# A change to a kernel

A Trainium2 kernel in Tile for eight cores. Each change is traced through the code before it is run; then its result is given, and at the end why.

## The inputs

From the reference program:

~~~python
D_MODEL = 2048
BATCH = 1
SEQ = 512
DEPTH = 1
D_MIX = D_MODEL
NSA_WIDTH = D_MIX // 2
NSA_HEAD_DIM = 64
NSA_HEADS = NSA_WIDTH // NSA_HEAD_DIM
NSA_KV_HEADS = 4
NSA_GROUP = NSA_HEADS // NSA_KV_HEADS
NSA_KV_WIDTH = NSA_KV_HEADS * NSA_HEAD_DIM
CMP_BLOCK = 32
CMP_STRIDE = 16
CMP_HIDDEN = 4 * NSA_HEAD_DIM
SEL_BLOCK = 64
SEL_TOP = 8
SEL_BONUS = 1.0e4
WINDOW = 512
Q_BLOCK = 128
HGRN_WIDTH = D_MIX - NSA_WIDTH
HGRN_HEAD_DIM = 128
HGRN_HEADS = HGRN_WIDTH // HGRN_HEAD_DIM
HGRN_CHUNK = 64
EPS = 1e-6
NEG_INF = -1e30
IN_SPLITS = [NSA_WIDTH] + [NSA_KV_WIDTH] * 6 + [3 * NSA_HEADS, NSA_WIDTH] + [HGRN_WIDTH] * 4
D_IN = sum(IN_SPLITS)
kernel_name = "hymba_nsa_hgrn2_layer"
_drawn_inputs = setup_float32
def setup_float32(seed: int = 0) -> dict:
    key = jax.random.key(0)
    ks = jax.random.split(key, 16)
    nrm = lambda k, shape, s: jax.random.normal(k, shape, dtype=jnp.float32) * s
    gain = lambda k, shape: 1.0 + nrm(k, shape, 0.02)
    return {
        "x": nrm(ks[0], (BATCH, SEQ, D_MODEL), 1.0),
        "norm_in": gain(ks[1], (DEPTH, D_MODEL)),
        "w_in": nrm(ks[2], (DEPTH, D_MODEL, D_IN), D_MODEL ** -0.5),
        "cmp_pe_k": nrm(ks[3], (DEPTH, CMP_BLOCK, NSA_HEAD_DIM), 0.1),
        "cmp_w1_k": nrm(ks[4], (DEPTH, CMP_BLOCK * NSA_HEAD_DIM, CMP_HIDDEN), (CMP_BLOCK * NSA_HEAD_DIM) ** -0.5),
        "cmp_w2_k": nrm(ks[5], (DEPTH, CMP_HIDDEN, NSA_HEAD_DIM), CMP_HIDDEN ** -0.5),
        "cmp_pe_v": nrm(ks[6], (DEPTH, CMP_BLOCK, NSA_HEAD_DIM), 0.1),
        "cmp_w1_v": nrm(ks[7], (DEPTH, CMP_BLOCK * NSA_HEAD_DIM, CMP_HIDDEN), (CMP_BLOCK * NSA_HEAD_DIM) ** -0.5),
        "cmp_w2_v": nrm(ks[8], (DEPTH, CMP_HIDDEN, NSA_HEAD_DIM), CMP_HIDDEN ** -0.5),
        "lower_bounds": nrm(ks[9], (DEPTH + 1, HGRN_WIDTH), 0.1),
        "nsa_out_norm": gain(ks[10], (DEPTH, NSA_WIDTH)),
        "hgrn_out_norm": gain(ks[11], (DEPTH, HGRN_WIDTH)),
        "w_out": nrm(ks[12], (DEPTH, D_MIX, D_MODEL), D_MIX ** -0.5),
        "final_norm": gain(ks[13], (D_MODEL,)),
    }
def setup_float32(seed=0):
    import zlib
    import numpy as np
    out = dict(_drawn_inputs(seed))
    spreads = {}
    factors = {'norm_in': 2.769,
     'cmp_pe_k': 8.0,
     'nsa_out_norm': 32.608,
     'hgrn_out_norm': 31.459,
     'final_norm': 7.692,
     'cmp_pe_v': 4.57}
    for name, (base, spread) in spreads.items():
        noise = np.random.default_rng([zlib.crc32(name.encode()), seed]).standard_normal(out[name].shape)
        drawn = base * np.exp(spread * noise) if base else spread * noise
        out[name] = __import__('jax').numpy.asarray(drawn.astype(out[name].dtype))
    for name, factor in factors.items():
        out[name] = (out[name] * factor).astype(out[name].dtype)
    return out
def setup_inputs():
    return {k: jnp.asarray(v).astype(jnp.bfloat16) for k, v in setup_float32(0).items()}
~~~

## The kernel

This version passes the check below. Parts that the changes do not touch are left out, as marked.

~~~python
import numpy as np
import ml_dtypes
import concourse.bass as bass
from concourse import mybir
BF = mybir.dt.bfloat16
F32 = mybir.dt.float32
ACT = mybir.ActivationFunctionType
ALU = mybir.AluOpType
AX = mybir.AxisListType
S = 512
D = 2048
NT = 4
NK = 16
NEG = -1e30
EPS = 1e-6
def input_shard_spec():
    return {}
def _consts():
    p = np.arange(128)[:, None]
    f = np.arange(128)[None, :]
    ident = (p == f).astype(np.float32)
    m1 = np.where(f > p, NEG, 0.0)
# ... lines 23 to 34 left out
    for l in range(7):
        L = 1 << l
# ... lines 37 to 57 left out
def _slopes():
    s = (2.0 ** (-8.0 * np.arange(1, 17) / 16)).astype(np.float32)
    hi = s.astype(ml_dtypes.bfloat16)
    lo = (s - hi.astype(np.float32)).astype(ml_dtypes.bfloat16)
    out = np.zeros((8, NT, 2, 32), ml_dtypes.bfloat16)
    for c in range(8):
        for h in range(2):
            out[c, :, h, 0] = hi[2 * c + h]
            out[c, :, h, 1] = lo[2 * c + h]
    return out.reshape(8, NT * 64)
def kernel(tc, ins, outs):
    nc = tc.nc
    pid = nc.sync.partition_id()
    grp = pid // 2
    apid = nc.scalar.partition_id()
    sp = nc.sync
    aq = nc.scalar
    w_in = ins["w_in"][0]
    GRP = [list(range(8))]
    idn, cpk = _consts()
# ... lines 78 to 81 left out
    with tc.sbuf_pool(name="sb", bufs=1) as sb, tc.sbuf_pool(name="wk", bufs=3) as wk, \
            tc.psum_pool(name="ps", bufs=1) as ps:
        NB = {"mm": 3, "st": 2, "ob": 2, "pm": 1}
        def bank(tag="mm", dt=F32):
            return ps.tile([128, 512 if dt == F32 else 1024], dt, name=tag, tag=tag, bufs=NB[tag])
        mhalf = sb.tile([128, 8], F32, name="mhalf")
        nc.gpsimd.memset(mhalf[:], -0.5)
        def rpow(dst, src):
            nc.gpsimd.tensor_tensor(dst, src, mhalf[:, 0:src.shape[1]], op=ALU.pow)
        identt = sb.tile([128, 128], BF, name="identt")
        ident = identt[:]
        sp.dma_start(out=ident, in_=idram[:, :])
        rows = sb.tile([128, 128], BF, name="rows")
        nc.vector.memset(rows[:], 0.0)
        grow = sb.tile([128, 128], BF, name="grow")
        nc.vector.memset(grow[:], 0.0)
        sp.dma_start(out=grow[0:16, :], in_=ins["norm_in"][0].rearrange("(k p) -> k p", p=128))
        aq.dma_start(out=rows[32:48, :], in_=ins["cmp_pe_k"][0].rearrange("(j h) d -> j (h d)", h=2))
        aq.dma_start(out=rows[64:80, :], in_=ins["cmp_pe_v"][0].rearrange("(j h) d -> j (h d)", h=2))
        aq.dma_start(out=rows[96:98, :], in_=ins["lower_bounds"][:, bass.ds(apid * 128, 128)])
        aq.dma_start(out=rows[98:99, :], in_=ins["nsa_out_norm"][:, bass.ds(apid * 128, 128)])
        aq.dma_start(out=rows[99:100, :], in_=ins["hgrn_out_norm"][:, bass.ds(apid * 128, 128)])
        xtt = sb.tile([128, NT * 8 * 258], BF, name="xtt", tag="xt")
        xt = xtt[:, 0:NT * D].rearrange("p (i d) -> p i d", i=NT)
        x2 = ins["x"][0].rearrange("(i p) d -> p i d", p=128)
        def wload(tile, c0, off, n):
            sp.dma_start(out=tile[:, :, c0:c0 + n],
                         in_=w_in[:, bass.ds(off, n)].rearrange("(k p) c -> p k c", p=128))
        wT1 = sb.tile([128, NK, 128], BF, name="wT1")
        wT2 = sb.tile([128, NK, 128], BF, name="wT2")
        wT3 = sb.tile([128, NK, 128], BF, name="wT3")
        wT4 = sb.tile([128, NK, 128], BF, name="wT4")
        wT5 = sb.tile([128, NK, 128], BF, name="wT5")
        wN1 = sb.tile([128, NK, 262], BF, name="wN1")
        wN2 = sb.tile([128, NK, 256], BF, name="wN2")
        for i in range(2):
            sp.dma_start(out=xt[:, i, :], in_=x2[:, i, :])
        wload(wT5, 0, pid * 128 + 4656, 128)
        for i in range(2, NT):
            sp.dma_start(out=xt[:, i, :], in_=x2[:, i, :])
        wload(wT2, 0, grp * 64 + 1536, 64)
        wload(wT2, 64, grp * 64 + 2048, 64)
        wload(wT3, 0, pid * 128, 128)
        maug = sb.tile([128, NT, 64], BF, name="maug")
        sp.dma_start(out=maug[:].rearrange("p i c -> p (i c)"), in_=sdram[bass.ds(pid, 1), :].to_broadcast([128, NT * 64]))
        maug4 = maug[:].rearrange("p i (h c) -> p i h c", h=2)
        kaug = [sb.tile([128, 512], BF, name=f"kaug{b}") for b in range(2)]
        kcaug = sb.tile([128, 128], BF, name="kcaug")
        nc.gpsimd.memset(kcaug[0:64, :], 0.0)
        sp.dma_start(out=kaug[0][64:72, :], in_=adram[:, 0:512])
        sp.dma_start(out=kaug[1][64:72, :], in_=adram[:, 512:1024])
        sp.dma_start(out=kcaug[64:72, :], in_=adram[:, 1024:1152])
        cp = sb.tile([128, 128 * 2 + 128 + 512 + 1024], BF, name="cp")
        sp.dma_start(out=cp[:, 0:896], in_=cdram[:, 0:896])
        wload(wT4, 0, pid * 128 + 3632, 128)
        wload(wT1, 0, grp * 64 + 1024, 64)
        wload(wT1, 64, grp * 64 + 1280, 64)
        m1 = cp[:, 0:128]
        m2 = cp[:, 128:256]
        mc1 = cp[:, 256:384].rearrange("p (i n) -> p i n", i=NT)
        mc2 = cp[:, 384:896]
        hm = cp[:, 896:1920].rearrange("p (l t) -> p l t", l=8)
        wload(wN1, 0, grp * 64 + 1792, 64)
        wload(wN1, 64, grp * 64 + 2304, 64)
        wload(wN1, 128, pid * 6 + 2560, 6)
        wload(wN1, 134, pid * 128 + 2608, 128)
        sp.dma_start(out=cp[:, 896:1920], in_=cdram[:, 896:1920])
        w1 = sb.tile([128, 2, NK, 256], BF, name="w1", tag="w1")
        sp.dma_start(out=w1[:, 0], in_=ins["cmp_w1_k"][0].rearrange("(k p) c -> p k c", p=128))
        sp.dma_start(out=w1[:, 1], in_=ins["cmp_w1_v"][0].rearrange("(k p) c -> p k c", p=128))
        w2 = sb.tile([128, 2, 128], BF, name="w2")
        sp.dma_start(out=w2[:, :, 0:64], in_=ins["cmp_w2_k"][0].rearrange("(k p) c -> p k c", p=128))
        sp.dma_start(out=w2[:, :, 64:128], in_=ins["cmp_w2_v"][0].rearrange("(k p) c -> p k c", p=128))
        wload(wN2, 0, pid * 128 + 5680, 128)
        wload(wN2, 128, pid * 128 + 6704, 128)
        wo = sb.tile([128, NK, 256], BF, name="wo")
        wod = ins["w_out"][0].rearrange("(a r p) c -> p r a c", a=2, p=128)
        wo4 = wo[:].rearrange("p (r a) c -> p r a c", a=2)
        for a in range(2):
            sp.dma_start(out=wo4[:, :, a, :], in_=wod[:, :, a, bass.ds(pid * 256, 256)])
        xres = sb.tile([128, NT, 256], BF, name="xres")
        sp.dma_start(out=xres[:], in_=x2[:, :, bass.ds(pid * 256, 256)])
        fbc = sb.tile([128, 256], BF, name="fbc")
        sp.dma_start(out=fbc[:], in_=ins["final_norm"][None, bass.ds(pid * 256, 256)].to_broadcast([128, 256]))
        pg = bank("ob", BF)
        nc.tensor.transpose(pg[:, 0:128], grow[:], ident)
        gcol = sb.tile([128, 16, 1], F32, name="gcol")
        nc.vector.tensor_copy(gcol[:, :, 0], pg[:, 0:16])
        pr = bank("pm", BF)
        nc.tensor.transpose(pr[:, 0:128], rows[:], ident)
        cols = sb.tile([128, 128], BF, name="cols")
        nc.vector.tensor_copy(cols[:], pr[:, 0:128])
        dl = sb.tile([128, 1], F32, name="dl")
        nc.vector.tensor_tensor(dl[:], cols[:, 96:97], cols[:, 97:98], op=ALU.subtract)
        ogn = sb.tile([128, 2], F32, name="ogn")
        nc.vector.tensor_copy(ogn[:], cols[:, 98:100])
        thl = sb.tile([128, 1], F32, name="thl")
        nc.scalar.activation(thl[:], dl[:], ACT.Tanh, scale=0.5)
        fB = sb.tile([128, 1], F32, name="fB")
        fA = sb.tile([128, 1], F32, name="fA")
        fnB = sb.tile([128, 1], F32, name="fnB")
        nc.vector.tensor_scalar(fB[:], thl[:], -0.25, 0.25, op0=ALU.mult, op1=ALU.add)
        nc.vector.tensor_scalar(fA[:], fB[:], -1.0, 1.0, op0=ALU.mult, op1=ALU.add)
        nc.vector.tensor_scalar(fnB[:], fB[:], -1.0, None, op0=ALU.mult)
        hT = sb.tile([128, NK, S], BF, name="hT", tag="hT")
        bf_ = bank()
        ss2 = sb.tile([128, NT, 2], F32, name="ss2")
        def transpose_x(i):
            ti = slice(i * 128, (i + 1) * 128)
            for g in range(2):
                pt = bank("st" if g else "mm", BF)
                for k in range(8):
                    kk = 8 * g + k
                    nc.tensor.transpose(pt[:, k * 128:(k + 1) * 128], xt[:, i, kk * 128:(kk + 1) * 128], ident)
                nd = 4 if g else 8
                nc.vector.tensor_tensor(hT[:, 8 * g:8 * g + nd, ti], pt[:, 0:nd * 128].rearrange("p (k t) -> p k t", t=128),
                                        gcol[:, 8 * g:8 * g + nd, :].to_broadcast([128, nd, 128]), op=ALU.mult)
                for k in range(nd, 8):
                    nc.scalar.activation(hT[:, 8 * g + k, ti], pt[:, k * 128:(k + 1) * 128], ACT.Copy,
                                         scale=gcol[:, 8 * g + k, :])
        def squares(i):
            for g in range(2):
                jk = wk.tile([128, 1024], BF, name="junk", tag="junk" if i < 3 else "junkv", bufs=2 if i < 3 else 1)
                xs = xt[:, i, g * 1024:(g + 1) * 1024]
                if i < 3:
                    nc.scalar.activation(jk[:], xs, ACT.Square, accum_out=ss2[:, i, g:g + 1])
                else:
                    nc.vector.scalar_tensor_tensor(jk[:], xs, 1.0, xs, op0=ALU.mult, op1=ALU.mult,
                                                   accum_out=ss2[:, i, g:g + 1])
        def first(i):
            ti = slice(i * 128, (i + 1) * 128)
            for k in range(NK):
                nc.tensor.matmul(bf_[:, ti], lhsT=wT5[:, k, :], rhs=hT[:, k, ti], start=(k == 0), stop=(k == NK - 1))
        ss = sb.tile([128, NT], F32, name="ss")
        rstd = sb.tile([128, NT], F32, name="rstd")
        nrA = sb.tile([128, NT, 3], F32, name="nrA")
        hrstd = sb.tile([128, NT], F32, name="hrstd")
        rh = sb.tile([128, 2, NT], BF, name="rh")
        rbc = sb.tile([128, S], F32, name="rbc")
        def statistics():
            nc.vector.tensor_tensor(ss[:], ss2[:, :, 0], ss2[:, :, 1], op=ALU.add)
            nc.vector.tensor_scalar(rstd[:], ss[:], 1.0 / D, EPS, op0=ALU.mult, op1=ALU.add)
            for q, w in enumerate((4.0 / 64, 4.0 / 128, 4.0 * EPS)):
                nc.vector.tensor_scalar(nrA[:, :, q], rstd[:], w, None, op0=ALU.mult)
            yield
            rpow(rstd[:], rstd[:])
            yield
            nc.vector.tensor_scalar(hrstd[:], rstd[:], 0.5, None, op0=ALU.mult)
            nc.vector.tensor_copy(rh[:, 0, :], rstd[:])
            nc.vector.tensor_tensor(rh[:, 1, :], rstd[:], rh[:, 0, :], op=ALU.subtract)
            yield
        def broadcast_rstd():
            rb = bank("pm")
            for i in range(NT):
                for q in range(2):
                    nc.tensor.matmul(rb[:, i * 128:(i + 1) * 128], lhsT=rh[:, q, i:i + 1].to_broadcast([128, 128]),
                                     rhs=ident, start=(q == 0), stop=(q == 1))
            yield
            nc.vector.tensor_copy(rbc[:], rb[:])
            yield
        def projT(w, evac):
            b = bank()
            for k in range(NK):
                nc.tensor.matmul(b[:], lhsT=w[:, k, :], rhs=hT[:, k, :], start=(k == 0), stop=(k == NK - 1))
                if k % 4 == 3:
                    yield
            yield from evac(b)
        Ks, Qs = [], []
        for l in range(9):
            kb = sb.tile([128, S], BF, name=f"kb{l}")
            qb = sb.tile([128, S], BF, name=f"qb{l}")
            if 0 < l < 7:
                nc.gpsimd.memset(kb[:], 0.0)
            if l < 7:
                nc.gpsimd.memset(qb[:], 0.0)
            Ks.append(kb)
            Qs.append(qb)
        fz = sb.tile([128, S], F32, name="fz")
        th = sb.tile([128, S], F32, name="th")
        ff = sb.tile([128, S], F32, name="ff")
        KS = sb.tile([128, S], F32, name="KS")
        qh = sb.tile([128, S], F32, name="qh")
        QP = sb.tile([128, S], F32, name="QP")
        qhb = sb.tile([128, S], BF, name="qhb")
        def evac_f():
            nc.vector.tensor_tensor(fz[:], bf_[:], rbc[:], op=ALU.mult)
            yield
            nc.scalar.activation(th[:], fz[:], ACT.Tanh, scale=0.5)
            yield
            nc.vector.tensor_scalar(ff[:], th[:], fB[:], fA[:], op0=ALU.mult, op1=ALU.add)
            yield
        def evac_ks():
            nc.gpsimd.tensor_scalar(KS[:], th[:], fnB[:], fB[:], op0=ALU.mult, op1=ALU.add)
            yield
        def evac_q(b):
            nc.vector.tensor_tensor(qh[:], b[:], rbc[:], op=ALU.mult)
            yield
            nc.vector.tensor_tensor(QP[:], qh[:], ff[:], op=ALU.mult)
            yield
        def evac_qhb():
            nc.scalar.activation(qhb[:], qh[:], ACT.Copy)
            yield
        def evac_k(b):
            for a in range(2):
                nc.vector.tensor_tensor(kaug[a][0:64, :], b[64 * a:64 * a + 64, :], rbc[64 * a:64 * a + 64, :], op=ALU.mult)
            yield
        qaug = [sb.tile([128, S], BF, name=f"qaug{h}") for h in range(2)]
        def evac_qa(b):
            for h in range(2):
                nc.vector.scalar_tensor_tensor(qaug[h][0:64, :], b[64 * h:64 * h + 64, :], 0.125,
                                               rbc[64 * h:64 * h + 64, :], op0=ALU.mult, op1=ALU.mult)
            yield
        def augrows(nr, i0, i1):
            pm = bank("pm", BF)
            for i in range(i0, i1):
                nc.tensor.transpose(pm[0:64, i * 128:(i + 1) * 128], maug[:, i, :], ident)
            yield
            for h in range(2):
                nc.vector.tensor_copy(qaug[h][64:64 + nr, i0 * 128:i1 * 128], pm[32 * h:32 * h + nr, i0 * 128:i1 * 128])
            yield
        kcB = [sb.tile([128, 264], BF, name=f"kcB{b}") for b in range(2)]
        kcA = [sb.tile([128, 256], BF, name=f"kcA{b}") for b in range(2)]
        for a in range(2):
            nc.gpsimd.tensor_copy(kcA[a][:, 248:256], cols[:, 32 + 32 * a:40 + 32 * a])
            nc.gpsimd.tensor_copy(kcB[a][:, 256:264], cols[:, 40 + 32 * a:48 + 32 * a])
        def evac_c(b):
            for a in range(2):
                src = b[64 * a:64 * a + 64, :].rearrange("p (s e) -> p e s", e=2)
                r = rbc[64 * a:64 * a + 64, :].rearrange("p (s e) -> p e s", e=2)
                for e in range(2):
                    nc.vector.tensor_tensor(kcB[a][64 * e:64 * e + 64, 0:256], src[:, e, :], r[:, e, :], op=ALU.mult)
                nc.vector.tensor_copy(kcA[a][:, 0:248], kcB[a][:, 0:248])
            yield
        Tl = [ff]
        def halves(l):
            L = 1 << l
            return [t[:].rearrange("p (b h t) -> p b h t", h=2, t=L) for t in (QP, KS, Qs[l], Ks[l])]
        def double_q(l):
            q3, _, qd, _ = halves(l)
            nc.scalar.activation(qd[:, :, 1, :], q3[:, :, 1, :], ACT.Copy)
            yield
            if l < 8:
                nb = S // (2 << l)
                t3 = Tl[l][:, 0:2 * nb].rearrange("p (b h) -> p b h", h=2)
                nc.vector.tensor_tensor(q3[:, :, 1, :], q3[:, :, 1, :], t3[:, :, 0:1].to_broadcast([128, nb, 1 << l]), op=ALU.mult)
                T2 = sb.tile([128, nb], F32, name=f"T{l}")
                nc.vector.tensor_tensor(T2[:], t3[:, :, 0], t3[:, :, 1], op=ALU.mult)
                Tl.append(T2)
                yield
        def double_k(l):
            _, k3, _, kd = halves(l)
            if l == 0:
                nc.scalar.activation(Ks[0][:], KS[:], ACT.Copy)
            else:
                nc.scalar.activation(kd[:, :, 0, :], k3[:, :, 0, :], ACT.Copy)
            yield
            if l < 8:
                nb = S // (2 << l)
                t3 = Tl[l][:, 0:2 * nb].rearrange("p (b h) -> p b h", h=2)
                nc.gpsimd.tensor_tensor(k3[:, :, 0, :], k3[:, :, 0, :], t3[:, :, 1:2].to_broadcast([128, nb, 1 << l]), op=ALU.mult)
                yield
        nm = sb.tile([128, NT, 2, 3], F32, name="nm")
        def rowmax(i, h, a):
            ti = slice(i * 128, (i + 1) * 128)
            n = (i + 1) * 128
            lg = bank("st")
            nc.tensor.matmul(lg[:, 0:n], lhsT=qaug[h][0:66, ti], rhs=kaug[a][0:66, 0:n], start=True, stop=False)
            nc.tensor.matmul(lg[:, i * 128:n], lhsT=ident, rhs=m1, start=False, stop=True)
            yield
            nc.vector.tensor_reduce(nm[:, i, h, a:a + 1], lg[:, 0:n], axis=AX.X, op=ALU.max)
            yield
        A7, A8, AM = {}, {}, {}
        def cross7(c):
            bk = bank("st")
            nc.tensor.matmul(bk[:, 0:128], lhsT=Ks[7][:, (c - 1) * 128:c * 128], rhs=Qs[7][:, c * 128:(c + 1) * 128], start=True, stop=True)
            A7[c] = sb.tile([128, 128], BF, name=f"a7{c}")
            yield
            nc.scalar.activation(A7[c][:], bk[:, 0:128], ACT.Copy)
            yield
        def cross8(s):
            bk = bank("st")
            nc.tensor.matmul(bk[:, 0:256], lhsT=Ks[8][:, s * 128:(s + 1) * 128], rhs=Qs[8][:, 256:512], start=True, stop=True)
            A8[s] = sb.tile([128, 256], BF, name=f"a8{s}")
            yield
            nc.scalar.activation(A8[s][:], bk[:, 0:256], ACT.Copy)
            yield
        def within(c, g):
            cs = slice(c * 128, (c + 1) * 128)
            if g == 0:
                AM[c] = sb.tile([128, 8, 128], BF, name=f"am{c}")
            bk = bank("st")
            for l4 in range(4):
                l = g * 4 + l4
                kk = Ks[0] if l == 7 else Ks[l]
                qq = qhb if l == 7 else Qs[l]
                nc.tensor.matmul(bk[:, l4 * 128:(l4 + 1) * 128], lhsT=kk[:, cs], rhs=qq[:, cs], start=True, stop=True)
            yield
            nc.vector.tensor_tensor(AM[c][:, g * 4:(g + 1) * 4, :], bk[:].rearrange("p (l t) -> p l t", l=4),
                                    hm[:, g * 4:(g + 1) * 4, :], op=ALU.mult)
            yield
        hids = []
        def compress(a, hh):
            if not hids:
                hids.append(bank("ob"))
            hid = hids[0]
            o = (a * 2 + hh) * 32
            for j in range(NK):
                src = kcA if j < 8 else kcB
                nc.tensor.matmul(hid[:, o:o + 32], lhsT=w1[:, a, j, hh * 128:(hh + 1) * 128],
                                 rhs=src[a][:, j:j + 249:8], start=(j == 0), stop=(j == NK - 1))
            yield
        def gelu():
            hb = sb.tile([128, 4, 1], F32, name="hb")
            hid3 = hids[0][:, 0:128].rearrange("p (a n) -> p a n", a=4)
            nc.vector.tensor_copy(hb[:], hid3[:, :, 31:32])
            u = sb.tile([128, 4, 31], F32, name="u")
            nc.vector.tensor_tensor(u[:], hid3[:, :, 0:31], hb[:].to_broadcast([128, 4, 31]), op=ALU.add)
            u2 = sb.tile([128, 4, 31], F32, name="u2")
            nc.vector.tensor_tensor(u2[:], u[:], u[:], op=ALU.mult)
            nc.vector.tensor_scalar(u2[:], u2[:], 0.044715, 1.0, op0=ALU.mult, op1=ALU.add)
            nc.vector.tensor_tensor(u2[:], u2[:], u[:], op=ALU.mult)
            yield
            nc.scalar.activation(u2[:], u2[:], ACT.Tanh, scale=0.7978845608028654)
            yield
            nc.vector.scalar_tensor_tensor(ge[:, :, 0:31], u2[:], 1.0, u[:], op0=ALU.add, op1=ALU.mult)
            yield
        ge = sb.tile([128, 4, 128], BF, name="ge")
        nc.gpsimd.memset(ge[:], 0.0)
        vcaug = sb.tile([128, 65], BF, name="vcaug")
        nc.gpsimd.memset(vcaug[:, 64:65], 1.0)
        def kvcompressed():
            kcp = bank("pm")
            for hh in range(2):
                nc.tensor.matmul(kcp[:, 0:31], lhsT=w2[:, hh, :], rhs=ge[:, hh, 0:31], start=(hh == 0), stop=(hh == 1))
            for hh in range(2):
                nc.tensor.matmul(kcp[:, 64:128], lhsT=ge[:, 2 + hh, :], rhs=w2[:, hh, 64:128], start=(hh == 0), stop=(hh == 1))
            yield
            nc.vector.tensor_scalar(kcaug[0:64, 0:31], kcp[0:64, 0:31], 0.5, None, op0=ALU.mult)
            nc.vector.tensor_scalar(vcaug[:, 0:64], kcp[:, 64:128], 0.5, None, op0=ALU.mult)
            yield
        vaug = [sb.tile([128, NT, 65], BF, name=f"vaug{a}") for a in range(2)]
        for a in range(2):
            nc.gpsimd.memset(vaug[a][:, :, 64:65], 1.0)
        sza = sb.tile([128, NT, 128], F32, name="sza")
        gt = sb.tile([128, NT, 6], F32, name="gt")
        szh = sb.tile([128, NT, 128], F32, name="szh")
        vh = sb.tile([128, NT, 128], BF, name="vh")
        def rowmax_c(i0, i1):
            lgc = bank("st")
            for i in range(i0, i1):
                for h in range(2):
# ... lines 433 to 445 left out
        def natural1(i):
# ... lines 447 to 455 left out
            tz = wk.tile([128, 128], F32, name="tz", tag="tz")
# ... lines 457 to 461 left out
        mixT = [sb.tile([128, 2, 128], BF, name=f"mixT{i}") for i in range(NT)]
        mall = sb.tile([128, NT, 8, 256], BF, name="mall", tag="w1")
        yall = sb.tile([128, NT, 8, 258], BF, name="yall", tag="xt")
        out2 = outs[0][0].rearrange("(i p) d -> p i d", p=128)
        mxs = {}
        def natural2(i):
# ... lines 468 to 474 left out
            tz = wk.tile([128, 128], F32, name="tz", tag="tz")
# ... lines 476 to 479 left out
        def hgrn(c):
# ... lines 481 to 489 left out
            sq = wk.tile([128, 128], F32, name="sq", tag="sq")
            s1 = wk.tile([128, 1], F32, name="s1", tag="s1")
# ... lines 492 to 494 left out
            oz = wk.tile([128, 128], F32, name="ozh", tag="ozh")
            nc.vector.tensor_tensor(oz[:], ob[:, 0:128], szh[:, c, :], op=ALU.mult)
            st = wk.tile([128, 1], F32, name="sth", tag="sth")
# ... lines 498 to 501 left out
            mx = wk.tile([128, 128], BF, name="mxh", tag="mxh", bufs=4)
# ... lines 503 to 505 left out
        def mixed(i):
            pm = bank("pm", BF)
            for kind in range(2):
                nc.tensor.transpose(pm[:, kind * 128:(kind + 1) * 128], mxs[(i, kind)][:], ident)
            yield
            nc.vector.tensor_tensor(mixT[i][:], pm[:, 0:256].rearrange("p (a t) -> p a t", a=2),
                                    ogn[:].rearrange("p (a o) -> p a o", o=1).to_broadcast([128, 2, 128]), op=ALU.mult)
            yield
            inc = cc.remote_dma_broadcast_einops(mall[:, i], mixT[i][:].rearrange("p a t -> p (a t)"),
                                                 remote_sem=cc.sems[i], repeat="R p f -> S p R f")
            cc.wait_inc(cc.sems[i], inc, acquire=[mall[:, i]])
            yield
        def scores(i, u):
# ... lines 519 to 533 left out
            pT = wk.tile([128, 512], BF, name="pT", tag="pT", bufs=6)
# ... lines 535 to 552 left out
        def combine(i):
            o3 = obs[i][:, 0:390].rearrange("p (b d) -> p b d", b=6)
            sc6 = wk.tile([128, 6, 1], F32, name="sc6", tag="sc6")
            nc.vector.tensor_scalar(sc6[:], o3[:, :, 64:65], 1e-30, None, op0=ALU.max)
            nc.vector.reciprocal(sc6[:], sc6[:])
            nc.vector.tensor_tensor(sc6[:, :, 0], sc6[:, :, 0], gt[:, i, :], op=ALU.mult)
            o6 = wk.tile([128, 6, 64], F32, name="o6", tag="o6")
# ... lines 560 to 562 left out
            oc = wk.tile([128, 2, 64], F32, name="oc", tag="oc")
            nc.vector.tensor_tensor(oc[:], o6[:, :, 0, :], o6[:, :, 1, :], op=ALU.add)
            nc.vector.tensor_tensor(oc[:], oc[:], o6[:, :, 2, :], op=ALU.add)
            sq = wk.tile([128, 128], F32, name="sq", tag="sq")
            s2 = wk.tile([128, 2], F32, name="s2", tag="s2")
            for h in range(2):
                nc.vector.scalar_tensor_tensor(sq[:, h * 64:(h + 1) * 64], oc[:, h, :], 1.0, oc[:, h, :], op0=ALU.mult,
                                               op1=ALU.mult, accum_out=s2[:, h:h + 1])
            st = wk.tile([128, 2], F32, name="sta", tag="sta")
            nc.vector.tensor_scalar(st[:], s2[:], nrA[:, i, 0:1], nrA[:, i, 2:3], op0=ALU.mult, op1=ALU.add)
            yield
            rpow(st[:], st[:])
            yield
            mx = wk.tile([128, 128], BF, name="mxa", tag="mxa", bufs=4)
# ... lines 577 to 581 left out
        def project(i):
            b = bank()
            nc.tensor.matmul(b[:, 0:256], lhsT=ident, rhs=xres[:, i, :], start=True, stop=False)
            for k in range(NK):
                r, a = k // 2, k % 2
                nc.tensor.matmul(b[:, 0:256], lhsT=mall[:, i, r, a * 128:(a + 1) * 128], rhs=wo[:, k, :],
                                 start=False, stop=(k == NK - 1))
                if k % 4 == 3:
                    yield
            ys = wk.tile([128, 258], BF, name="ys", tag="ys", bufs=4)
            sfp = wk.tile([128, 1], F32, name="sfp", tag="sfp", bufs=2)
            jy = wk.tile([128, 256], BF, name="jy", tag="jy", bufs=2)
            nc.scalar.activation(jy[:], b[:, 0:256], ACT.Square, accum_out=sfp[:])
            yield
            nc.vector.tensor_tensor(ys[:, 0:256], b[:, 0:256], fbc[:], op=ALU.mult)
            nc.vector.tensor_copy(ys[:, 256:257], sfp[:])
            nc.vector.tensor_tensor(ys[:, 257:258], sfp[:], ys[:, 256:257], op=ALU.subtract)
            yield
            inc = cc.remote_dma_broadcast_einops(yall[:, i], ys[:], remote_sem=cc.sems[4 + i],
# ... lines 601 to 603 left out
        def finish(i):
            sf = wk.tile([128, 1], F32, name="sf", tag="sf")
            nc.vector.tensor_reduce(sf[:], yall[:, i, :, 256:258], axis=AX.XY, op=ALU.add)
            nc.vector.tensor_scalar(sf[:], sf[:], 1.0 / D, EPS, op0=ALU.mult, op1=ALU.add)
            yield
            rpow(sf[:], sf[:])
            yield
            of = wk.tile([128, 8, 256], BF, name="of", tag="of", bufs=2)
            nc.vector.tensor_scalar(of[:], yall[:, i, :, 0:256], sf[:], None, op0=ALU.mult)
            sp.dma_start(out=out2[:, i, :], in_=of[:].rearrange("p r c -> p (r c)"))
            yield
        T = {}
        BONUS = (12.0, 8.0, 4.0, 0.0)
        PRIO = {}
        AT0 = 16.7
        def task(key, gen, segs, deps=(), at=0.0, take=(), give=()):
            segs = [(x[0], x[1], list(x[2]) if len(x) > 2 else []) for x in segs]
            segs[0][2].extend(deps)
            T[key] = dict(gen=gen, segs=segs, at=at, take=take, give=give)
        def chunks(pe, *post, rest=()):
            return [("PE", pe)] * 4 + list(post)
        E = mybir.EngineType
        with tc.manual_schedule(engines={E.PE, E.Activation, E.DVE}):
            squares(0)
            transpose_x(0)
            transpose_x(1)
            squares(1)
            first(0)
            transpose_x(2)
            first(1)
            transpose_x(3)
            squares(2)
            squares(3)
            first(2)
            first(3)
        def nothing():
            yield
        R4 = range(NT)
        task("bf", nothing, [("none", 0.0)], take=[(0, "mm")])
        task("stat", statistics, [("DVE", 0.5), ("Pool", 1.0), ("DVE", 0.4)], at=AT0 + 2.7)
        task("rb", broadcast_rstd, [("PE", 0.5), ("DVE", 0.6)], deps=["stat"], take=[(0, "pm")], give=[(1, "rb", "pm")])
        task("evf", evac_f, [("DVE", 0.62), ("ACT", 0.55), ("DVE", 0.46)], deps=["rb", "bf"], give=[(0, "bf", "mm")])
        task("ks", evac_ks, [("Pool", 0.8)], deps=[("evf", 1)])
        MM = dict(take=[(0, "mm")])
        task("Tk", lambda: projT(wT2, evac_k), chunks(1.05, ("DVE", 1.2, ["rb"])), at=AT0, give=[(4, "Tk", "mm")], **MM)
        task("Tqa", lambda: projT(wT3, evac_qa), chunks(1.05, ("DVE", 1.2, ["rb"])), at=19.9, give=[(4, "Tqa", "mm")], **MM)
        task("aug2", lambda: augrows(2, 0, NT), [("PE", 0.26), ("DVE", 0.66)], at=20.3, take=[(0, "pm")], give=[(1, "aug2", "pm")])
        task("Tq", lambda: projT(wT4, evac_q), chunks(1.05, ("DVE", 0.6, ["rb"]), ("DVE", 0.6, ["evf"])), at=23.8,
             give=[(4, "Tq", "mm")], **MM)
        task("qhb", evac_qhb, [("ACT", 0.52)], deps=[("Tq", 4)])
        for l in range(9):
            task(("dq", l), lambda l=l: double_q(l), [("ACT", 0.31)] + [("DVE", (0.67, 0.54, 0.47)[l] if l < 3 else 0.42)] * (l < 8),
                 deps=[("dq", l - 1)] if l else ["Tq"])
            task(("dk", l), lambda l=l: double_k(l), [("ACT", 0.31 if l else 0.5)] + [("Pool", 0.57 if l else 0.79)] * (l < 8),
                 deps=[("dk", l - 1), ("dq", l - 1)] if l else ["ks"])
        task("Tc", lambda: projT(wT1, evac_c), chunks(1.05, ("DVE", 1.9, ["rb"])), at=26.7, give=[(4, "Tc", "mm")], **MM)
        for i in R4:
            for h in range(2):
                for a in range(2):
                    k = ("pu", i, h, a)
                    task(k, lambda i=i, h=h, a=a: rowmax(i, h, a), [("PE", 0.066 * (i + 2)), ("DVE", 0.06 + 0.134 * (i + 1))],
                         deps=["Tk", "Tqa", "aug2"], take=[(0, "st")], give=[(1, k, "st")])
        for q in range(4):
            task(("cmp", q), lambda q=q: compress(q // 2, q % 2), [("PE", 0.35)], deps=["Tc"], at=38.6 if q < 2 else 41.6,
                 take=[(0, "ob")] if q == 0 else ())
        task("gelu", gelu, [("DVE", 1.25), ("ACT", 0.2), ("DVE", 0.2)], deps=[("cmp", q) for q in range(4)], give=[(0, ("cmp", 0), "ob")])
        task("kvc", kvcompressed, [("PE", 0.1), ("DVE", 0.24)], deps=["gelu"], take=[(0, "pm")], give=[(1, "kvc", "pm")])
        GR = [(0, 2), (2, 4)]
        for g, (i0, i1) in enumerate(GR):
            task(("lgc", g), lambda i0=i0, i1=i1: rowmax_c(i0, i1), [("PE", 0.14), ("DVE", 0.8)],
                 deps=["kvc", "aug2"] + [("pu", i, h, a) for i in range(i0, i1) for h in range(2) for a in range(2)],
                 take=[(0, "st")], give=[(1, ("lgc", g), "st")])
            task(("aug8", g), lambda i0=i0, i1=i1: augrows(8, i0, i1), [("PE", 0.13), ("DVE", 0.4)], deps=[("lgc", g)],
                 take=[(0, "pm")], give=[(1, ("aug8", g), "pm")])
        for c in (1, 3):
            task(("x7", c), lambda c=c: cross7(c), [("PE", 0.07), ("ACT", 0.16)], deps=[("dq", 7), ("dk", 7)],
                 take=[(0, "st")], give=[(1, ("x7", c), "st")])
        for q in range(2):
            task(("x8", q), lambda q=q: cross8(q), [("PE", 0.13), ("ACT", 0.26)], deps=[("dq", 8), ("dk", 8)],
                 take=[(0, "st")], give=[(1, ("x8", q), "st")])
        for c in R4:
            for g in range(2):
                task(("am", c, g), lambda c=c, g=g: within(c, g), [("PE", 0.26), ("DVE", 0.6)],
                     deps=[("dq", 3), ("dk", 3)] if g == 0 else [("dq", 6), ("dk", 6), "qhb"],
                     at=37.0, take=[(0, "st")], give=[(1, ("am", c, g), "st")])
        for i in R4:
            task(("n1", i), lambda i=i: natural1(i), chunks(0.54, ("ACT", 0.8, ["stat"]), ("DVE", 0.27)), at=33.4, give=[(5, ("n1", i), "mm")], **MM)
            task(("n2", i), lambda i=i: natural2(i), chunks(0.52, ("ACT", 0.5, ["stat"]), ("DVE", 0.2)), at=46.5, give=[(5, ("n2", i), "mm")], **MM)
        for i in R4:
            d = [("am", i, 0), ("am", i, 1), ("n2", i)]
            if i in (1, 3):
                d += [("x7", i), ("n2", i - 1)]
            if i >= 2:
                d += [("x8", 0), ("x8", 1), ("n2", 0), ("n2", 1)]
            task(("hg", i), lambda i=i: hgrn(i), [("PE", 0.066 * (8 + (i % 2) + 2 * (i >= 2))), ("ACT", 0.25), ("DVE", 0.4), ("Pool", 0.5), ("DVE", 0.2)],
                 deps=d, take=[(0, "ob")], give=[(2, ("hg", i), "ob")])
            for u in (4, 0, 1, 2, 3):
                task(("S", i, u), lambda i=i, u=u: scores(i, u), [("PE", 0.26 if u == 4 else 0.066 * (i + 2)), ("ACT", 0.26 if u == 4 else 0.06 + 0.105 * (i + 1))],
                     deps=[("aug8", i // 2)], take=[(0, "st"), (1, "pt")], give=[(1, ("S", i, u), "st")])
                task(("V", i, u), lambda i=i, u=u: values(i, u), [("PE", 0.07 if u == 4 else 0.035 * (i + 1))],
                     deps=[("S", i, u)] + ([("V", i, 4)] if u != 4 else []) + [("n1", j) for j in range(i + 1)],
                     take=[(0, "ob")] if u == 4 else (), give=[(0, ("S", i, u), "pt")])
            task(("cb", i), lambda i=i: combine(i), [("DVE", 1.1), ("DVE", 1.25), ("Pool", 0.66), ("DVE", 0.4)],
                 deps=[("n1", i)] + [("V", i, u) for u in range(5)], give=[(0, ("V", i, 4), "ob")])
            task(("mx", i), lambda i=i: mixed(i), [("PE", 0.14), ("DVE", 0.34), ("Pool", 0.15), ("DMA", 1.5), ("x", 1.0)],
                 deps=[("cb", i), ("hg", i)], take=[(0, "pm")], give=[(1, ("mx", i), "pm")])
            task(("pj", i), lambda i=i: project(i), chunks(0.52, ("ACT", 0.36), ("DVE", 0.6), ("Pool", 0.15), ("x", 0.2), ("DMA", 1.5), ("x", 1.2)),
                 deps=[("mx", i)], at=50.8, give=[(5, ("pj", i), "mm")], **MM)
            task(("fin", i), lambda i=i: finish(i), [("DVE", 0.3), ("Pool", 0.5), ("DVE", 0.66), ("x", 1.0), ("DMA", 1.56)], deps=[("pj", i)])
        def lat(a, b):
            return 0.1 if a == b or a in ("Pool", "ACT", "x", "DMA") else 0.2
        rank, succ = {}, {}
        for k, x in T.items():
            for n, (e, d, dep) in enumerate(x["segs"]):
                dep = [p if p not in T else (p, len(T[p]["segs"]) - 1) for p in dep]
                dep = [p if isinstance(p, tuple) and p[0] in T else (p[0], p[1]) for p in dep]
                if n:
                    dep.append((k, n - 1))
# ... lines 722 to 724 left out
        def get_rank(q):
            if q not in rank:
                (k, n) = q
                e, d, _ = T[k]["segs"][n]
                tail = max([get_rank(s_) + lat(e, T[s_[0]]["segs"][s_[1]][0]) for s_ in succ.get(q, ())], default=0.0)
                rank[q] = d + tail + (BONUS[k[1]] if k[0] == "fin" and n == 0 else 0.0) - PRIO.get(k, 0.0)
            return rank[q]
        free = {"mm": [0.0] * 3, "st": [0.0] * 2, "ob": [0.0] * 2, "pm": [0.0], "pt": [0.0] * 6}
        eng = {"PE": AT0, "DVE": AT0 + 2.7, "ACT": AT0 + 2.7, "Pool": 0.0, "DMA": 0.0}
# ... lines 734 to 772 left out
~~~

## The check

Each version is built for the chip and then run in the instruction-level simulator with its race detector on. The run must end, and the outputs must be finite and agree with the reference within bounds. A version can fail by a data race, a semaphore race, a deadlock, NaN or inf, wrong values, a read of memory that it has not written, or a refusal by the build. The simulator fills memory that was never written with NaN and refuses most reads of bytes that still belong to an earlier tile. Tile gives a tile its slot at its first write; tiles of one tag take their slots in the order in which the code first writes them, while other ready work may be reordered; a deadlock over slots is found when the kernel is built.

## Change 1, to the kernel above

~~~diff
--- before.py
+++ after.py
@@ -114,11 +114,11 @@
         wT5 = sb.tile([128, NK, 128], BF, name="wT5")
         wN1 = sb.tile([128, NK, 262], BF, name="wN1")
         wN2 = sb.tile([128, NK, 256], BF, name="wN2")
-        for i in range(2):
+        for i in range(NT):
             sp.dma_start(out=xt[:, i, :], in_=x2[:, i, :])
-        wload(wT5, 0, pid * 128 + 4656, 128)
-        for i in range(2, NT):
-            sp.dma_start(out=xt[:, i, :], in_=x2[:, i, :])
+        for g in range(2):
+            sp.dma_start(out=wT5[:, 8 * g:8 * g + 8, :],
+                         in_=w_in[g * 1024:(g + 1) * 1024, bass.ds(pid * 128 + 4656, 128)].rearrange("(k p) c -> p k c", p=128))
         wload(wT2, 0, grp * 64 + 1536, 64)
         wload(wT2, 64, grp * 64 + 2048, 64)
         wload(wT3, 0, pid * 128, 128)
@@ -167,22 +167,23 @@
         nc.tensor.transpose(pg[:, 0:128], grow[:], ident)
         gcol = sb.tile([128, 16, 1], F32, name="gcol")
         nc.vector.tensor_copy(gcol[:, :, 0], pg[:, 0:16])
-        pr = bank("pm", BF)
-        nc.tensor.transpose(pr[:, 0:128], rows[:], ident)
         cols = sb.tile([128, 128], BF, name="cols")
-        nc.vector.tensor_copy(cols[:], pr[:, 0:128])
         dl = sb.tile([128, 1], F32, name="dl")
-        nc.vector.tensor_tensor(dl[:], cols[:, 96:97], cols[:, 97:98], op=ALU.subtract)
         ogn = sb.tile([128, 2], F32, name="ogn")
-        nc.vector.tensor_copy(ogn[:], cols[:, 98:100])
         thl = sb.tile([128, 1], F32, name="thl")
-        nc.scalar.activation(thl[:], dl[:], ACT.Tanh, scale=0.5)
         fB = sb.tile([128, 1], F32, name="fB")
         fA = sb.tile([128, 1], F32, name="fA")
         fnB = sb.tile([128, 1], F32, name="fnB")
-        nc.vector.tensor_scalar(fB[:], thl[:], -0.25, 0.25, op0=ALU.mult, op1=ALU.add)
-        nc.vector.tensor_scalar(fA[:], fB[:], -1.0, 1.0, op0=ALU.mult, op1=ALU.add)
-        nc.vector.tensor_scalar(fnB[:], fB[:], -1.0, None, op0=ALU.mult)
+        def columns():
+            pr = bank("pm", BF)
+            nc.tensor.transpose(pr[:, 0:128], rows[:], ident)
+            nc.vector.tensor_copy(cols[:], pr[:, 0:128])
+            nc.vector.tensor_tensor(dl[:], cols[:, 96:97], cols[:, 97:98], op=ALU.subtract)
+            nc.vector.tensor_copy(ogn[:], cols[:, 98:100])
+            nc.scalar.activation(thl[:], dl[:], ACT.Tanh, scale=0.5)
+            nc.vector.tensor_scalar(fB[:], thl[:], -0.25, 0.25, op0=ALU.mult, op1=ALU.add)
+            nc.vector.tensor_scalar(fA[:], fB[:], -1.0, 1.0, op0=ALU.mult, op1=ALU.add)
+            nc.vector.tensor_scalar(fnB[:], fB[:], -1.0, None, op0=ALU.mult)
         hT = sb.tile([128, NK, S], BF, name="hT", tag="hT")
         bf_ = bank()
         ss2 = sb.tile([128, NT, 2], F32, name="ss2")
@@ -193,25 +194,24 @@
                 for k in range(8):
                     kk = 8 * g + k
                     nc.tensor.transpose(pt[:, k * 128:(k + 1) * 128], xt[:, i, kk * 128:(kk + 1) * 128], ident)
-                nd = 4 if g else 8
+                nd = 3 if g else 8
                 nc.vector.tensor_tensor(hT[:, 8 * g:8 * g + nd, ti], pt[:, 0:nd * 128].rearrange("p (k t) -> p k t", t=128),
                                         gcol[:, 8 * g:8 * g + nd, :].to_broadcast([128, nd, 128]), op=ALU.mult)
                 for k in range(nd, 8):
                     nc.scalar.activation(hT[:, 8 * g + k, ti], pt[:, k * 128:(k + 1) * 128], ACT.Copy,
                                          scale=gcol[:, 8 * g + k, :])
-        def squares(i):
+        def squares(i, eng):
             for g in range(2):
-                jk = wk.tile([128, 1024], BF, name="junk", tag="junk" if i < 3 else "junkv", bufs=2 if i < 3 else 1)
+                jk = wk.tile([128, 1024], BF, name="junk", tag=f"junk{eng}", bufs=1)
                 xs = xt[:, i, g * 1024:(g + 1) * 1024]
-                if i < 3:
+                if eng == 0:
                     nc.scalar.activation(jk[:], xs, ACT.Square, accum_out=ss2[:, i, g:g + 1])
                 else:
-                    nc.vector.scalar_tensor_tensor(jk[:], xs, 1.0, xs, op0=ALU.mult, op1=ALU.mult,
-                                                   accum_out=ss2[:, i, g:g + 1])
-        def first(i):
-            ti = slice(i * 128, (i + 1) * 128)
-            for k in range(NK):
-                nc.tensor.matmul(bf_[:, ti], lhsT=wT5[:, k, :], rhs=hT[:, k, ti], start=(k == 0), stop=(k == NK - 1))
+                    (nc.vector if eng == 1 else nc.gpsimd).scalar_tensor_tensor(
+                        jk[:], xs, 1.0, xs, op0=ALU.mult, op1=ALU.mult, accum_out=ss2[:, i, g:g + 1])
+        def first(g, c0, c1):
+            for k in range(8 * g, 8 * g + 8):
+                nc.tensor.matmul(bf_[:, c0:c1], lhsT=wT5[:, k, :], rhs=hT[:, k, c0:c1], start=(k == 0), stop=(k == NK - 1))
         ss = sb.tile([128, NT], F32, name="ss")
         rstd = sb.tile([128, NT], F32, name="rstd")
         nrA = sb.tile([128, NT, 3], F32, name="nrA")
@@ -367,7 +367,7 @@
             yield
         def within(c, g):
             cs = slice(c * 128, (c + 1) * 128)
-            if g == 0:
+            if c not in AM:
                 AM[c] = sb.tile([128, 8, 128], BF, name=f"am{c}")
             bk = bank("st")
             for l4 in range(4):
@@ -615,7 +615,7 @@
         T = {}
         BONUS = (12.0, 8.0, 4.0, 0.0)
         PRIO = {}
-        AT0 = 16.7
+        AT0 = 16.0
         def task(key, gen, segs, deps=(), at=0.0, take=(), give=()):
             segs = [(x[0], x[1], list(x[2]) if len(x) > 2 else []) for x in segs]
             segs[0][2].extend(deps)
@@ -623,19 +623,20 @@
         def chunks(pe, *post, rest=()):
             return [("PE", pe)] * 4 + list(post)
         E = mybir.EngineType
+        SQ = (0, 0, 0, 0)
         with tc.manual_schedule(engines={E.PE, E.Activation, E.DVE}):
-            squares(0)
             transpose_x(0)
             transpose_x(1)
-            squares(1)
-            first(0)
             transpose_x(2)
-            first(1)
+            squares(0, SQ[0])
             transpose_x(3)
-            squares(2)
-            squares(3)
-            first(2)
-            first(3)
+            for i in range(1, NT):
+                squares(i, SQ[i])
+            first(0, 0, 384)
+            first(0, 384, 512)
+            columns()
+            first(1, 0, 384)
+            first(1, 384, 512)
         def nothing():
             yield
         R4 = range(NT)
@@ -664,7 +665,7 @@
                     task(k, lambda i=i, h=h, a=a: rowmax(i, h, a), [("PE", 0.066 * (i + 2)), ("DVE", 0.06 + 0.134 * (i + 1))],
                          deps=["Tk", "Tqa", "aug2"], take=[(0, "st")], give=[(1, k, "st")])
         for q in range(4):
-            task(("cmp", q), lambda q=q: compress(q // 2, q % 2), [("PE", 0.35)], deps=["Tc"], at=38.6 if q < 2 else 41.6,
+            task(("cmp", q), lambda q=q: compress(q // 2, q % 2), [("PE", 0.35)], deps=["Tc"] + [("cmp", 0)] * (q > 0), at=38.6 if q < 2 else 41.6,
                  take=[(0, "ob")] if q == 0 else ())
         task("gelu", gelu, [("DVE", 1.25), ("ACT", 0.2), ("DVE", 0.2)], deps=[("cmp", q) for q in range(4)], give=[(0, ("cmp", 0), "ob")])
         task("kvc", kvcompressed, [("PE", 0.1), ("DVE", 0.24)], deps=["gelu"], take=[(0, "pm")], give=[(1, "kvc", "pm")])
~~~

### Trace

1. The hunks, in the diff's order:
 - Loads: all four `xt` DMAs come first, then `wT5` in two DMAs over `wT5[:, 8*g:8*g+8, :]`.
 - `columns()`: the transpose of `rows` into `pr` (tag "pm"), and the writes of `cols`, `dl`, `ogn`, `thl`, `fB`, `fA`, `fnB`, move into a function.
 - `transpose_x`: `nd` becomes 3 for g=1.
 - `squares(i, eng)`: tag `junk{eng}`, `bufs=1`.
 - `first(g, c0, c1)`: eight k values over a column range of `bf_` (one "mm" bank).
 - `within`: the allocation guard becomes `if c not in AM`.
 - `AT0` is 16.0.
 - The manual block gets a new order and calls `columns()` between the `first` calls.
 - "cmp" tasks 1 to 3 depend on ("cmp", 0).

2. Loads. For g=0, `w_in[0:1024, ...]` with `(k p) c -> p k c` and p=128 gives k=8, shape [128, 8, 128], matching `wT5[:, 0:8, :]`. For g=1, rows 1024 to 2047 fill k 8 to 15. All 16 k are written before `first` reads them in traced order, so Tile orders the matmuls after the DMAs. The `xt` loop covers i=0..3, as before.

3. `transpose_x` with `nd=3`. At g=1 the vector op writes `hT[:, 8:11, ti]` from 384 columns of `pt`, with `gcol[:, 8:11, :]` broadcast to [128, 3, 128]. The scalar loop covers k=3..7, which is `hT` 11 to 15. All 16 slices are written once. Both engines may read PSUM, and `pt` fills one 2 KiB bank of 1024 bf16. Is a collision of the two readers of one bank possible? Tile serializes same-bank pairs of two engines, and the earlier split of 4 and 4 had the same pair, so 3 and 5 changes only the sizes.

4. `squares`. `SQ = (0, 0, 0, 0)`, so only `nc.scalar.activation(jk[:], xs, ACT.Square, accum_out=...)` runs. The gpsimd branch is never reached. Trips i=0..3, g=0..1 write all eight columns of `ss2`. Slot `junk0` is used eight times by one engine and nothing reads it; Tile orders each reuse. `statistics` is traced after these writes. This closes.

5. `columns()`. Who writes `cols`, and who reads it first? The old text wrote it at the top level with `nc.vector.tensor_copy(cols[:], pr[:, 0:128])`, before anything else. After the change that line is inside `def columns()`, whose only printed call is in the `manual_schedule` block.
 The readers of `fB`, `fA` and `fnB` are `evac_f` and `evac_ks`, which are generators started from tasks defined after the block. `ogn` is read in `mixed`, another task. Those reads come after the call.
 The remaining printed readers are these lines, after the definition of `augrows`:
 `for a in range(2):`
 `nc.gpsimd.tensor_copy(kcA[a][:, 248:256], cols[:, 32 + 32 * a:40 + 32 * a])`
 `nc.gpsimd.tensor_copy(kcB[a][:, 256:264], cols[:, 40 + 32 * a:48 + 32 * a])`

6. Are those lines inside a function that runs later? Their indentation equals that of `kcB = [...]` and of `def evac_c(b)`, so they are at the level of the pool `with`. They are executed while the kernel is traced, when that point in the text is reached. The text order is: `cols = sb.tile(...)`, `def columns()`, ..., the four gpsimd copies, ..., `with tc.manual_schedule`, `columns()`.
 At a=0 the copies read `cols[:, 32:40]` and `cols[:, 40:48]`. At a=1 they read `cols[:, 64:72]` and `cols[:, 72:80]`. These are the `cmp_pe_k` and `cmp_pe_v` columns. At that point no instruction has written any byte of `cols`.

7. Can the scheduler put the write first anyway? Dependencies come from the access history in traced order. With the read traced first, the later vector write of `cols` is a write after a read: it must wait for the gpsimd copies, not the reverse. `manual_schedule` names PE, Activation and DVE only, and a reordering of Pool work could not cross that edge. So the four copies read a tile without contents on every schedule. `cols` is a fresh name in `sb` with its own tag, and its slot is given at its first write, which comes after the read. The read is therefore either rejected outright, or returns the fill of memory never written, NaN, into `kcA` and `kcB`, which `compress` feeds into the hidden layer of the compression.

8. `first(g, c0, c1)`. In the old order each column range got all 16 k before the next range began. The new PE order is `first(0, 0, 384)`, `first(0, 384, 512)`, the transpose of `columns()`, `first(1, 0, 384)`, `first(1, 384, 512)`. `start=(k == 0)` is true for k=0 in both of the first two calls; `stop` is true only at k=15.
 Does the second start harm the first range? On PSUM the Trainium skill states that a matmul that starts a group clears the written bits of the whole 2 KiB bank over the quadrants it writes, not just its own columns, and that a later matmul without the flag overwrites where the bit is clear.

9. By hand: after `first(0, 0, 384)`, columns 0:384 hold the sum of k=0..7 with bits set. `first(0, 384, 512)` at k=0 clears the bits of all 512 columns on all 128 partitions, then sets 384:512. `first(1, 0, 384)` at k=8 has start false and finds clear bits on 0:384, so it overwrites, and k=9..15 add. Columns 0:384 end with k=8..15 alone. Columns 384:512 are right. `evac_f` then reads a half sum for three quarters of the tokens, giving wrong finite gates. This is a second certain fault, but it produces finite wrong numbers and is seen only when outputs are compared.

10. The "pm" and "mm" slots. `pr` takes the single "pm" slot inside `columns()` and is released after the `cols` copy; `rb` follows. `bf_` is first written after the fourth `transpose_x`, so it is the fifth "mm" tile in first-write order and takes a slot freed by an earlier `pt`. No cycle arises from these.

11. `within` and "cmp". With `c not in AM`, whichever of g=0 or g=1 comes first allocates the tile, and the other finds it. The dependency on ("cmp", 0) makes `hids` be filled by the task that takes the "ob" slot. Both close. The left-out lines of `hgrn` and `scores` do not bear on these reads.

12. Weighing. Two faults are certain on every schedule: the read of `cols` before any write (steps 5 to 7) and the cleared bits in `bf_` (steps 8 and 9). The first concerns a tile with no writer before its reader, met while the kernel is built or as soon as those Pool copies run. The second shows up only at comparison with the reference. The forecast is a failure by a read of memory that was never written. NaN further on would be its consequence, and wrong values the fault behind it.

Verdict before the run: it reads memory that it has not written, or goes out of bounds (chance of passing: 2 in 100).

### Result

The version read memory that it had not written, or went out of bounds.

~~~text
concourse.bass_interp.WorkerFailure: Worker process crashed during simulation: 1 (exit code 1), 2 (exit code 1), 3 (exit code 1), 4 (exit code 1), 5 (exit code 1), 6 (exit code 1), 7 (exit code 1), 8 (exit code 1)
Worker 1 raised RuntimeError: Attempt to read data for sbuf tensor cols_176 (id: 29) accessed memory that's uninitialized
(The other workers' errors are in this exception's `raised`, and on stderr.)
~~~

## Trying a fix

Steps 5 to 7 found this fault: the message's `cols_176` is the tile `cols`, read uninitialized by the four `nc.gpsimd.tensor_copy` lines traced before `columns()`. They must follow its call. Steps 8 and 9 found the second fault, the repeated `start` in `first`, mended too.

~~~diff
--- before.py
+++ after.py
@@ -212,5 +212,5 @@
         def first(g, c0, c1):
             for k in range(8 * g, 8 * g + 8):
-                nc.tensor.matmul(bf_[:, c0:c1], lhsT=wT5[:, k, :], rhs=hT[:, k, c0:c1], start=(k == 0), stop=(k == NK - 1))
+                nc.tensor.matmul(bf_[:, c0:c1], lhsT=wT5[:, k, :], rhs=hT[:, k, c0:c1], start=(k == 0 and c0 == 0), stop=(k == NK - 1))
         ss = sb.tile([128, NT], F32, name="ss")
         rstd = sb.tile([128, NT], F32, name="rstd")
@@ -302,7 +302,4 @@
         kcB = [sb.tile([128, 264], BF, name=f"kcB{b}") for b in range(2)]
         kcA = [sb.tile([128, 256], BF, name=f"kcA{b}") for b in range(2)]
-        for a in range(2):
-            nc.gpsimd.tensor_copy(kcA[a][:, 248:256], cols[:, 32 + 32 * a:40 + 32 * a])
-            nc.gpsimd.tensor_copy(kcB[a][:, 256:264], cols[:, 40 + 32 * a:48 + 32 * a])
         def evac_c(b):
             for a in range(2):
@@ -638,4 +635,7 @@
             first(1, 0, 384)
             first(1, 384, 512)
+        for a in range(2):
+            nc.gpsimd.tensor_copy(kcA[a][:, 248:256], cols[:, 32 + 32 * a:40 + 32 * a])
+            nc.gpsimd.tensor_copy(kcB[a][:, 256:264], cols[:, 40 + 32 * a:48 + 32 * a])
         def nothing():
             yield
~~~

The copies now read `cols` after its write and still precede `compress`. One `start`, at k=0 of columns 0:384, clears the bank; columns 384:512 then overwrite at k=0 and both ranges add through k=15. The fixed PE order keeps that start first. No tile is added, so space is unchanged. The remaining risk is a left-out reader of `cols`, or a check on the two interleaved groups; both look small. Chance of passing: 88 in 100.

The patched version stopped with an error in the simulator.

~~~text
concourse.bass_interp.WorkerFailure: Worker process crashed during simulation: 1 (exit code 1), 2 (exit code 1), 3 (exit code 1), 4 (exit code 1), 5 (exit code 1), 6 (exit code 1), 7 (exit code 1), 8 (exit code 1)
Worker 1 raised RuntimeError: I-406: start=False matmul into mm_184 outside an open accumulation group in that PSUM bank (none started, already stopped, or the data belongs to another group): missing start=True?
(The other workers' errors are in this exception's `raised`, and on stderr.)
~~~

### A second try, on top of the first

The run shows that the cause held and the uninitialized read is gone, but the patch to `first` fell short. The message names `mm_184`; eight `tile` calls on from `cols_176` (`dl`, `ogn`, `thl`, `fB`, `fA`, `fnB`, `hT`, `bf_`) that is likely `bf_`. The order of calls in the manual block interleaves two column ranges in its one bank. `first(1, 0, 384)` stops the group at k=15, after which `first(1, 384, 512)` continues at k=8 with start false, "already stopped"; the patched k=0 matmul at 384:512 also opened no group of its own. Restoring the start at k=0 alone would clear the unfinished range. A repair has to finish all sixteen k of one range before the next starts, which the order of the four calls decides.

~~~diff
--- before.py
+++ after.py
@@ -212,5 +212,5 @@
         def first(g, c0, c1):
             for k in range(8 * g, 8 * g + 8):
-                nc.tensor.matmul(bf_[:, c0:c1], lhsT=wT5[:, k, :], rhs=hT[:, k, c0:c1], start=(k == 0 and c0 == 0), stop=(k == NK - 1))
+                nc.tensor.matmul(bf_[:, c0:c1], lhsT=wT5[:, k, :], rhs=hT[:, k, c0:c1], start=(k == 0), stop=(k == NK - 1))
         ss = sb.tile([128, NT], F32, name="ss")
         rstd = sb.tile([128, NT], F32, name="rstd")
@@ -631,7 +631,7 @@
                 squares(i, SQ[i])
             first(0, 0, 384)
+            first(1, 0, 384)
+            columns()
             first(0, 384, 512)
-            columns()
-            first(1, 0, 384)
             first(1, 384, 512)
         for a in range(2):
~~~

Range 0:384 starts at k=0 and stops at k=15 before range 384:512 starts. That start clears only bits of finished data, as between the column ranges of the passing version. Each range sums k=0..15 in one group, and `columns()` writes another bank between them. No tile or slot is added, and the copies of `cols` still follow the call. What remains is a fault in a later stage that neither run reached. Chance of passing: 93 in 100.

The patched version passed the check.

The run confirms that both repairs together pass; it tested neither alone, and the patched version was not run on a chip. The patch cures both faults. It gives up working on columns 384:512 from the first half of `wT5` before `first(1, 0, 384)`. "A repair has to finish all sixteen k of one range" is too strong: `first(0, 0, 512)` and `first(1, 0, 512)` would form one group, untried.

## Why change 1 failed

Tile derives dependencies from the traced order, so a read traced before a tile's only writer gets no contents. Before the change the top-level copy into `cols` stood above its readers in the text. The rule comes from the message and the code.

A chip would be harmed too: the copies would take stale SBUF bytes in place of the position columns, and `compress` multiplies `kcA` and `kcB` with `w1`.

The second fault rests on the PSUM page of the Trainium skill: a start clears the bits of the whole bank over the quadrants it writes, so it must not fall inside another range's unfinished sum there. In this kernel the simulator also refuses a matmul with start false outside an open group. Before the change, each column range of `bf_` got all its k before the next one started.

The trace in hindsight. The forecast was right, and steps 5 to 7 decided it by comparing the text position of the four Pool copies with the call of `columns()`. The result settles step 7's open choice between rejection and NaN: the simulated read was refused. The second fault, in steps 8 and 9, was not reached in this run. The first try dropped the second start and was refused for a matmul with start false outside an open group, so the wrong values of the change's own form were never run; they rest on the PSUM page's clearing of a whole bank's bits. By that page's rules the first try's own sums would come out right; what refused it was the simulator's check of groups. Steps 9 and 12 say that the second fault shows only when outputs are compared. That is too strong: the message I-406 comes from a check that stops the run before any comparison, and the change's own form also continues columns 384:512 with start false after `first(1, 0, 384)` has stopped. In the patched version `first(1, 0, 384)` finishes columns 0:384 before `first(0, 384, 512)` starts its group, so the cleared bits no longer matter.

To carry over. When a top-level write is moved into a function called later, find every reader of that tile, at the top level or in a function, and check that it is still traced after the call.
